# A change to a kernel

A Trainium2 kernel in raw Bass. Each change is traced through the code before it is run; then its result is given, and at the end why.

## The inputs

From the reference program:

~~~python
D_MODEL = 1024
BATCH = 1
SEQ = 512
DEPTH = 2
ATT_HEADS = 8
ATT_KV_HEADS = 2
HEAD_DIM = 64
IDX_HEADS = 8
IDX_DIM = 64
TOPK_MAX = 256
Q_BLOCK = 128
ROPE_THETA = 10000.0
RWKV_HEADS = 4
RWKV_HEAD = 64
RWKV_DECAY_LORA = 32
RWKV_A_LORA = 32
RWKV_MV_LORA = 32
RWKV_GATE_LORA = 64
RWKV_GN_EPS = 64e-5
GDN_HEADS = 4
GDN_HEAD = 64
GDN_CONV = 4
GDN_CHUNK = 64
D_FF = 2816
NORM_EPS = 1e-6
ATT_W = ATT_HEADS * HEAD_DIM
KV_W = ATT_KV_HEADS * HEAD_DIM
RWKV_W = RWKV_HEADS * RWKV_HEAD
GDN_W = GDN_HEADS * GDN_HEAD
MIX_W = ATT_W + RWKV_W + GDN_W
ATT_SPLITS = (ATT_W, KV_W, KV_W, IDX_HEADS * IDX_DIM, IDX_DIM, IDX_HEADS)
RWKV_SPLITS = (RWKV_W, RWKV_W, RWKV_W, RWKV_DECAY_LORA, RWKV_A_LORA, RWKV_GATE_LORA)
GDN_SPLITS = (GDN_W, GDN_W, GDN_W, GDN_W, GDN_HEADS, GDN_HEADS)
RWKV_IN = sum(RWKV_SPLITS)
GROUP_SPLITS = (sum(ATT_SPLITS), RWKV_IN, sum(GDN_SPLITS))
IN_W = sum(GROUP_SPLITS)
GRID_W = 64
CTX_LEN = 256
N_EVEN = (DEPTH + 1) // 2
N_ODD = DEPTH // 2
def setup_inputs(seed=0):
    out = dict(first_inputs(seed))
    for name, value in second_inputs(seed + 1).items():
        if name != "x":
            out[name + "_2"] = value
    return out
def setup_inputs(seed=0):
    import zlib
    import numpy as np
    out = dict(_drawn_inputs(seed))
    spreads = {}
    factors = {'att_q_norm': 8.0,
     'att_k_norm': 8.0,
     'rwkv_a0': 3.08,
     'rwkv_gn_w': 5.625,
     'rwkv_gn_b': 5.206,
     'rwkv_v0': 8.0,
     'rwkv_v_down': 7.233,
     'rwkv_v_up': 7.099,
     'gdn_o_norm': 4.679,
     'ctx_2': 6.401,
     'ada_b_2': 2.751,
     'norm1_g_2': 2.783,
     'norm2_g_2': 4.311,
     'q_norm_g_2': 8.0,
     'kv_norm_g_2': 8.0,
     'q_gain_2': 8.0,
     'k_gain_2': 8.0}
    for name, (base, spread) in spreads.items():
        noise = np.random.default_rng([zlib.crc32(name.encode()), seed]).standard_normal(out[name].shape)
        drawn = base * np.exp(spread * noise) if base else spread * noise
        out[name] = __import__('jax').numpy.asarray(drawn.astype(out[name].dtype))
    for name, factor in factors.items():
        out[name] = (out[name] * factor).astype(out[name].dtype)
    return out
~~~

## The kernel

This version passes the check below. Parts that the changes do not touch are left out, as marked.

~~~python
from contextlib import ExitStack
import numpy as np
import concourse.bass as bass
from concourse import mybir
P = 128
T = 512
D = 1024
KD = D // P
FF = 2816
NF = FF // P
DEPTH = 2
TB = T // P
# ... lines 13 to 18 left out
FFN_ORDER = (7, 4, 5, 6, 0, 1, 2, 3)
# ... lines 20 to 28 left out
PHASES = []
# ... lines 30 to 61 left out
CONSTS = [("ident", P), ("ones", P), ("ones_head", P), ("rot", P), ("cos", T), ("sin", T), ("strict", P), ("incl", P),
# ... lines 63 to 74 left out
EPS_NORM, EPS_L2, EPS_GN, EPS_ONE = range(4)
# ... lines 76 to 82 left out
def build_program(nc, io, out):
    run = [n for n, _ in PHASES]
    stream_tiles = N_SLOTS
    with ExitStack() as ctx:
        def sb(name, shape, dt=F32):
            return ctx.enter_context(nc.sbuf_tensor(name, shape, dt))
        S = {}
# ... lines 90 to 138 left out
        mem = sb("mem", [P, 48, T])
        ps = ctx.enter_context(nc.psum_tensor("ps", [P, 8, T], F32))
        def const(name, lo=0, n=P):
            return consts[:, CONST_AT[name] + lo:CONST_AT[name] + lo + n]
# ... lines 143 to 149 left out
        def eps(which):
            return const("eps", which, 1)
# ... lines 152 to 159 left out
        def rec_out(m):
            if m < 7:
                return rw[:, m, 1:T + 1]
            if m < 13:
# ... lines 164 to 170 stand in the diff
            return slice(n * P, (n + 1) * P)
        def by_block(ap):
            return ap.rearrange("p c (n t) -> p c n t", t=P)
# ... lines 174 to 211 left out
        def raw_parts(name):
            if RAW[name].startswith("ffn"):
# ... lines 214 to 217 left out
        def raw_order(name):
            return FFN_ORDER if RAW[name].startswith("ffn") else tuple(range(KD))
        def raw_gain(name, k):
# ... lines 221 to 223 left out
            return param("ffn_g" if name.startswith("ffn") else "mix_g", KD * n + k)
        def raw_rstd(name):
            return mem[:, 27 if name.startswith("ffn") else 47, :]
        ATT_ORDER = (0, 3, 2, 1)
# ... lines 228 to 247 left out
        ITEMS = [(n, c, hh) for n in ATT_ORDER for c in range(4) for hh in range(2)]
        def probs_unit(i):
            return core_mem[:, S_P + i, :] if i < 2 else sq[:, i - 2, :]
        N_PAIRS = len(ITEMS) // 2
# ... lines 252 to 281 left out
        def units_before(u, first):
            return sum(v not in UNITS_LAST for v in range(first, u + 1))
# ... lines 284 to 323 left out
        sem("basics_loaded", "consts_loaded", "w_hi_ready", "w_lo_ready", "w_used", "out_stored")
        sem("sq_ready", "ss_ready", "std_ready", "rtok_ready", "rstd_ready", "hf_ready", "h_hi_ready", "h_ready", "x_ready")
# ... lines 326 to 330 left out
        sem("proj_out", "rot_ready", "roped", "head_sq", "head_sum", "head_std", "head_inv", "head_spread", "head_done")
        sem("wi_ready", "v_ready", "v_out", "index_ready", "relu_ready", "score_added", "bonus_taken")
        sem("s_ready", "max_ready", "p_ready", "p_turned", "pt_out", "pv_done", "o_taken", "ot_ready", "y_att_out")
        sem("shifted", "lora_in", "lora_ready", "gates_ready", "decay_in", "decay_ready", "kk_in", "vf_moved", "vd_ready", "vd_out",
            "vu_ready", "v_gate", "bonus_in", "bonus_sum", "rwkv_ready", "turned", "turned_out")
        sem("conv_ready", "sp_in", "sp_ln", "g_ready", "beta_ready", "g_turned", "g_taken", "spread_taken", "eg_ready", "dt_ready",
            "kd_ready", "gdn_ready")
# ... lines 338 to 346 left out
        def _(sp):
# ... lines 348 to 350 left out
            sp.dma_start(x[:, 0:half, :], x_t[:, 0:half, :]).then_inc(x_loaded[0], 16)
            sp.dma_start(consts[:, 0:first], io["consts"][:, 0:first]).then_inc(S["basics_loaded"], 16)
            levels, merge = CONST_AT["levels"], CONST_AT["levels"] + SMALL_LEVEL * P
            sp.dma_start(consts[:, last:levels], io["consts"][:, last:levels]).then_inc(S["basics_loaded"], 16)
            sp.dma_start(params[:, :], io["params"]).then_inc(S["basics_loaded"], 16)
            sp.dma_start(x[:, half:, :], x_t[:, half:, :]).then_inc(x_loaded[1], 16)
            for s in range(RING):
                sp.dma_start(w_raw[:, s, :], io["tiles"][s]).then_inc(w_loaded[s], 16)
            sp.dma_start(consts[:, first:last], io["consts"][:, first:last]).then_inc(S["consts_loaded"], 16)
            sp.dma_start(consts[:, levels:], io["consts"][:, merge:merge + P]).then_inc(S["consts_loaded"], 16)
            sp.dma_start(lora[:, :, :], io["lora"].rearrange("l p n -> p l n")).then_inc(S["consts_loaded"], 16)
            sp.dma_start(v_down[:, :, :], io["v_down"].rearrange("(c p) n -> p c n", p=P)).then_inc(S["consts_loaded"], 16)
            sp.dma_start(v_up[:, :], io["v_up"]).then_inc(S["consts_loaded"], 16)
            base = BASE["mla_in"]
            reordered = [base + p for p in range(len(MLA_ORDER)) if MLA_ORDER[p] != p]
            def load_tile(t, skipped=0):
                sp.wait_ge(S["w_used"], t + 1 - RING)
                tile = base + MLA_ORDER[t - base] if t in reordered else t + skipped
                sp.dma_start(w_raw[:, t % RING, :], io["tiles"][tile]).then_inc(w_loaded[t % RING], 16)
            def load_tiles(start, stop, skipped=0):
# ... lines 371 to 373 left out
                with sp.Fori(whole.start, whole.stop) as i:
                    for r in range(RING):
                        sp.wait_ge(S["w_used"], RING * i + (r + 1 - RING))
                        sp.dma_start(w_raw[:, r, :], io["tiles"][RING * i + (r + skipped)]).then_inc(w_loaded[r], 16)
                for t in range(RING * whole.stop, stop):
                    load_tile(t, skipped)
            def spread_gates(l):
                sp.wait_ge(S["beta_ready"], l + 1)
                sp.dma_start(gates[0], mem[ROW_B:ROW_B + 4, U_MISC, :]).then_inc(S["gates_moved"], 16)
                sp.wait_ge(S["gates_moved"], 32 * l + 16)
                sp.wait_ge(S["bonus_sum"], l + 1)
                for h in range(4):
                    sp.dma_start(core_mem[HD * (h % 2):HD * (h % 2) + HD, R_SQ + h // 2, :], gates[0, h].partition_broadcast(HD)).then_inc(S["beta_spread"], 16)
                sp.wait_ge(S["g_ready"], l + 1)
                sp.dma_start(gates[1], soft).then_inc(S["gates_moved"], 16)
                sp.wait_ge(S["gates_moved"], 32 * l + 32)
                sp.wait_ge(S["bonus_taken"], l + 1)
                for h in range(4):
                    sp.dma_start(sil[HD * (h % 2):HD * (h % 2) + HD, h // 2, :], gates[1, h].partition_broadcast(HD)).then_inc(S["g_spread"], 16)
                sp.wait_ge(S["conv_ready"], l + 1)
                for h in range(4):
                    sp.dma_start(mem[:, 20:24, blk(2 * (h % 2) + h // 2)], gates[1, h].rearrange("(n t) -> n t", t=P).partition_broadcast(P)).then_inc(S["dt_spread"], 16)
            def load_half_tiles(t, tile, part):
                sp.wait_ge(S["w_used"], t + 1 - RING)
                half = D // 2
                sp.dma_start(w_raw[:, t % RING, :].rearrange("p (k c) -> p k c", k=2),
                             io["tiles"][tile:tile + 2, :, half * part:half * part + half].rearrange("k p c -> p k c")).then_inc(w_loaded[t % RING], 16)
            start = RING
            for l in range(DEPTH):
                mix = BASE[f"mix_out{l}"]
# ... lines 404 to 411 left out
            load_tiles(start, reordered[0])
            for t in reordered:
                load_tile(t)
            sines = BASE["dft_time"] + 1
# ... lines 416 to 425 stand in the diff
                pool.wait_ge(S["w_hi_ready"], count)
                for at in range(0, D, D // 4):
                    part = slice(at, at + D // 4)
# ... lines 429 to 449 left out
        def _(act):
            seen = {}
            def due(name, n=1):
                seen[name] = seen.get(name, 0) + n
                return seen[name]
# ... lines 455 to 463 left out
            def square_x(n, k, updates):
                if updates:
                    act.wait_ge(S["x_ready"], KD * (updates - 1) + n + 1)
# ... lines 467 to 480 left out
            def norm_raw(name, updates):
# ... lines 482 to 488 left out
                nc.scalar.activation(rtok[:, :], ps[:, 7, 0:TB], ACT.Sqrt, scale=1.0 / D, bias=eps(EPS_NORM)).then_inc(S["std_ready"], 1)
                for t in seen.pop("late_tiles"):
                    round_tile(t)
                if name.startswith("ffn") and int(name[-1]) < 4:
                    load_cond(int(name[-1]))
                if name.startswith("ffn"):
                    load_silu()
                in_place = RAW[name].startswith("ffn")
                for n, k in enumerate(order):
# ... lines 498 to 507 left out
            def norm_x(order, updates, between=None, shift=None):
# ... lines 509 to 515 left out
                nc.scalar.activation(rtok[:, :], ps[:, 7, 0:TB], ACT.Sqrt, scale=1.0 / D, bias=eps(EPS_NORM)).then_inc(S["std_ready"], 1)
# ... lines 517 to 529 left out
            def round_h(chunks, shift=None):
                for n, k in enumerate(chunks):
# ... lines 532 to 539 left out
            def load_cond(n):
                for c, row in enumerate(cond_rows(n)):
# ... lines 542 to 548 left out
            def ffn(n, order, updates, shift=None):
# ... lines 550 to 592 left out
                if n < 2 * DEPTH + 1:
# ... lines 594 to 596 left out
                    for c in range(KD // 2):
                        square_x(c, FFN_ORDER[c], updates + 1)
                    if after:
                        for c in range(KD // 2):
                            raise_raw(after, FFN_ORDER[c])
# ... lines 602 to 607 left out
            def head_roots(bank, chunks, scale, which_eps, column=0):
                act.wait_ge(S["head_sum"], due("head_sum"))
                at, n = 2 * TB * column, 2 * TB * chunks
                nc.scalar.activation(head_tok[:, at:at + n], ps[:, bank, at:at + n], ACT.Sqrt, scale=scale, bias=eps(which_eps)).then_inc(S["head_std"], 1)
            def attention(l, order, updates):
# ... lines 613 to 623 left out
                for m in range(ATT_TILES):
# ... lines 625 to 629 left out
                    if U_K <= m < U_K + 5:
                        act.wait_ge(S["proj_out"], done)
                        nc.scalar.activation(mem[:, 33 + m - U_K, :], mem[:, m, :], ACT.Square).then_inc(S["head_sq"], 1)
# ... lines 633 to 635 left out
                for m in range(REC_TILES):
# ... lines 637 to 648 left out
                    if m == 1:
                        head_roots(4, 5, 1.0 / HD, EPS_NORM)
# ... lines 651 to 661 left out
                def meanwhile(i):
                    if i == 1:
                        act.wait_ge(S["kk_in"], l + 1)
                        nc.scalar.activation(core_mem[:, R_SQ:R_SQ + 2, :], core_mem[:, R_KK:R_KK + 2, :], ACT.Square).then_inc(S["head_sq"], 1)
# ... lines 666 to 670 left out
                    if i == 4:
                        head_roots(0, 2, 1.0, EPS_L2)
# ... lines 673 to 693 left out
                    if i in (25, 26):
                        c = i - 25
                        for n in range(TB):
                            at = ST_GLAST + TB * c + n
# ... lines 698 to 710 stand in the diff
                    act.dma_start(sil[:, :, :], v_first.rearrange("c p t -> p c t")).then_inc(S["vf_moved"], 16)
                i0 = seen.get("items", 0)
                for j in range(N_PAIRS + 1):
                    for i in (2 * j - 2, 2 * j - 1) if j else ():
                        w = (ITEMS[i][0] + 1) * P
                        act.wait_ge(S["p_turned"], i0 + i + 1)
                        if i >= 2:
                            act.wait_ge(S["pv_done"], i0 + i - 1)
                        nc.scalar.activation(core_mem[:, S_PT + i % 2, 0:w], ps[:, 4 + i % 2, 0:w], ACT.Copy).then_inc(S["pt_out"], 1)
                    for i in (2 * j, 2 * j + 1) if j < N_PAIRS else ():
                        p = probs_unit(i % 4)[:, 0:(ITEMS[i][0] + 1) * P]
                        act.wait_ge(S["max_ready"], i0 + i + 1)
# ... lines 723 to 726 left out
                due("items", len(ITEMS))
            def factors_out():
                act.wait_ge(S["ot_ready"], due("ot"))
                nc.scalar.activation(core_mem[:, S_OUT, :], ps[:, 4, :], ACT.Copy).then_inc(S["o_factor"], 1)
            def turn_out(dest):
                n = due("turned")
# ... lines 733 to 739 stand in the diff
                factors_out()
                act.wait_ge(S["rwkv_ready"], l + 1)
                nc.scalar.activation(mem[:, 37:39, :], core_mem[:, G_CONV + 4:G_CONV + 6, :], ACT.Silu).then_inc(S["conv_act_v"], 1)
# ... lines 743 to 745 left out
                act.wait_ge(S["kd_ready"], l + 1)
# ... lines 747 to 758 left out
            def core_step(l, n):
# ... lines 760 to 773 left out
                if n < TB:
                    for g in range(2):
# ... lines 776 to 778 left out
                        for q in range(2):
                            low, odd, compact_rows = slice(64 * q, 64 * q + 32), slice(64 * q + 32, 64 * q + 64), slice(32 * q, 32 * q + 32)
                            nc.scalar.activation(inv[odd, :, low], half_heads(0)[odd, :, compact_rows], ACT.Copy)
                            ins = nc.scalar.activation(inv_t[low, :, odd], half_heads(HALF)[compact_rows, :, compact_rows], ACT.Copy)
# ... lines 783 to 800 left out
            def post(l, updates):
                act.wait_ge(S["y_out"], TB * (l + 1))
                nc.scalar.activation(mem[:, U_KG:U_KG + 2, :], mem[:, 37:39, :], ACT.Square).then_inc(S["head_sq"], 1)
                act.wait_ge(S["centred"], l + 1)
                nc.scalar.activation(mem[:, 33:35, :], rw[:, 0:2, 1:T + 1], ACT.Square).then_inc(S["head_sq"], 1)
                base = BASE[f"mix_out{l}"]
                head_roots(4, 2, 1.0 / HD, EPS_NORM)
                round_tile(base + 4)
                head_roots(4, 2, 1.0 / HD, EPS_GN)
# ... lines 810 to 813 left out
                for k in range(KD - 1):
                    square_x(k, k, updates + 1)
                    raise_raw(RAW_NEXT[f"mix_out{l}"], k)
# ... lines 817 to 821 left out
            def mla(order, updates):
                base = BASE["mla_in"]
                def load_ctx():
                    act.wait_ge(S["x_ready"], KD * updates)
# ... lines 826 to 843 left out
                for p, m in enumerate(MLA_ORDER):
# ... lines 845 to 852 left out
                    if p == 2:
                        act.wait_ge(S["ctx_sum"], 1)
                        nc.scalar.activation(mem2[:, CTX_STD, 0:CTX], ps[:, 6, 0:CTX], ACT.Sqrt, scale=1.0 / D, bias=eps(EPS_NORM)).then_inc(S["ctx_std"], 1)
# ... lines 856 to 860 left out
                    if p == 10:
                        act.wait_ge(S["lat_sum"], 1)
                        nc.scalar.activation(lat_factor[:, 0:TB], ps[:, 3, 0:TB], ACT.Sqrt, scale=1.0 / 384, bias=eps(EPS_NORM))
                        nc.scalar.activation(lat_factor[:, TB:], ps[:, 3, TB:TB + KB], ACT.Sqrt, scale=1.0 / 256, bias=eps(EPS_NORM)).then_inc(S["lat_std"], 1)
# ... lines 865 to 910 left out
                i0 = seen["items"]
                scale = float(QKD ** -0.5)
                for i in range(32):
                    act.wait_ge(S["max_ready"], i0 + i + 1)
                    if i >= 2:
                        act.wait_ge(S["p_turned"], i0 + i - 1)
# ... lines 917 to 935 left out
            def fourier(order, updates):
# ... lines 937 to 943 left out
                nc.scalar.activation(rtok[:, :], ps[:, 7, 0:TB], ACT.Sqrt, scale=1.0 / D, bias=eps(EPS_NORM)).then_inc(S["std_ready"], 1)
# ... lines 945 to 984 left out
        def _(dve):
            seen = {}
            def due(name, n=1):
                seen[name] = seen.get(name, 0) + n
                return seen[name]
# ... lines 990 to 1046 left out
            def ffn(n, gain, shift, gate):
# ... lines 1048 to 1088 left out
                for half in (1, 0):
                    for d, k in enumerate(FFN_ORDER[4 - 4 * half:8 - 4 * half]):
# ... lines 1091 to 1094 left out
                        nc.vector.scalar_tensor_tensor(x[:, k, :], ps[:, k, :], gate(k), x[:, k, :], ALU.mult, ALU.add).then_inc(S["x_ready"], 1)
# ... lines 1096 to 1117 left out
            def head_inverse(chunks, count, column=0):
# ... lines 1119 to 1123 left out
                nc.vector.tensor_copy(wide, inv.unsqueeze(2).to_broadcast([P, n, HD])).then_inc(S["head_inv"], 1)
            def attention(l):
# ... lines 1126 to 1202 left out
                def meanwhile(i):
# ... lines 1204 to 1209 left out
                                ins = V.tensor_tensor_scan(mem[:, 4 + c, blk(n)], const("ones"), mem[:, c, blk(n)], 0.0, ALU.mult, ALU.add)
# ... lines 1211 to 1253 left out
                    if i == 17:
                        dve.wait_ge(S["bonus_sum"], l + 1)
                        V.tensor_tensor(mem[:, U_BONUS:U_BONUS + 2, :], ps[:, 0:2, :], v, ALU.mult).then_inc(S["bonus_taken"], 1)
# ... lines 1257 to 1275 left out
                    if i == 10:
# ... lines 1277 to 1279 left out
                        for n in range(TB):
                            ins = V.tensor_tensor_scan(soft[:, blk(n)], const("ones")[ROW_A:ROW_A + 4, :], s[:, blk(n)], 0.0, ALU.mult, ALU.add)
                        ins.then_inc(S["g_ready"], 1)
                    if i == 19:
                        dve.wait_ge(S["g_turned"], l + 1)
                        V.tensor_scalar(stat[:, ST_GNEG:ST_GNEG + 16], ps[:, 0, 0:16], -1.0, None, ALU.mult).then_inc(S["g_taken"], 1)
# ... lines 1286 to 1288 left out
                i0 = seen.get("items", 0)
                for j in range(N_PAIRS):
                    if j % 4 == 1 and j > 1:
                        factors(i0 + 2 * (j - 1))
                    if j % 4 == 3 and j > 3:
                        outputs(i0 + 2 * (j - 3))
                    for i in (2 * j, 2 * j + 1):
                        n = ITEMS[i][0]
                        w = (n + 1) * P
                        dve.wait_ge(S["s_ready"], i0 + i + 1)
                        if i0 + i >= 4:
                            dve.wait_ge(S["p_turned"], i0 + i - 3)
                        mask = const("causal_neg") if n == 0 else mem[:, 39 + n, 0:w]
                        V.tensor_tensor_reduce(probs_unit(i % 4)[:, 0:w], ps[:, 2 + i % 2, 0:w], mask, -HD ** -0.5, -NEG, ALU.add, ALU.min,
                                               stat[:, ST_MAX + i:ST_MAX + i + 1]).then_inc(S["max_ready"], 1)
# ... lines 1304 to 1306 left out
                factors(i0 + len(ITEMS))
                due("items", len(ITEMS))
                dve.wait_ge(S["dt_spread"], 64 * (l + 1))
                dve.wait_ge(S["g_taken"], l + 1)
                for n in range(TB):
                    for h in range(4):
                        at = ST_GNEG + 4 * n + h
                        block = mem[:, 20 + n, blk(2 * (h % 2) + h // 2)]
                        ins = V.scalar_tensor_tensor(block, block, stat[:, at:at + 1], const("decay_neg"), ALU.add, ALU.add)
# ... lines 1316 to 1331 left out
            def derive_masks():
# ... lines 1333 to 1335 left out
                V.tensor_reduce(EIGHTH, by_16(const("ident")), AX_X, ALU.add)
                V.tensor_reduce(QUARTER, const("ident").rearrange("p (q c) -> p q c", c=32), AX_X, ALU.add)
                link(V.tensor_reduce(EYE16, const("ident").rearrange("p (b c) -> p c b", c=16), AX_X, ALU.add))
                V.tensor_reduce(HALF32, EIGHTH.rearrange("p (q two) -> p two q", two=2), AX_X, ALU.add)
                link(V.tensor_tensor(by_16(temp), by_16(const("strict")), EIGHTH.unsqueeze(2).to_broadcast([P, 8, 16]), ALU.mult))
                link(V.tensor_reduce(BLOCK16, temp.rearrange("p (q c) -> p c q", c=32), AX_X, ALU.add))
            def recurrences(l):
                V = nc.vector
                q, k, eg = (mem[:, u:u + 2, :] for u in (U_QG, U_KG, 41))
                head_inverse(mem[:, U_NORMED + 2:U_NORMED + 4, :], 2, 2)
                head_inverse(mem[:, U_NORMED:U_NORMED + 2, :], 2)
                beta = core_mem[:, R_SQ:R_SQ + 2, :]
                dve.wait_ge(S["beta_spread"], 64 * (l + 1))
                for c in range(2):
                    dve.wait_ge(S["head_spread"], due("head_spread"))
                    link(V.tensor_tensor(k[:, c, :], k[:, c, :], ps[:, c, :], ALU.mult))
                    ins = V.tensor_tensor(mem[:, 39 + c, :], k[:, c, :], beta[:, c, :], ALU.mult)
# ... lines 1353 to 1359 stand in the diff
                dve.wait_ge(S["y_att_out"], TB * (l + 1))
                dve.wait_ge(S["conv_act_v"], l + 1)
                V.tensor_tensor(mem[:, 37:39, :], mem[:, 37:39, :], beta, ALU.mult).then_inc(S["head_done"], 1)
                small_blocks(l, 0)
# ... lines 1364 to 1372 left out
            def take_grams(l, n):
# ... lines 1374 to 1376 left out
                for g in range(2):
                    dve.wait_ge(S["gram_ready"], 2 * b + g + 1)
                    V.tensor_tensor(halves(lower[:, g, 0:HALF]), halves(ps[:, g, 0:HALF]), const("strict").unsqueeze(1).to_broadcast([P, 2, P]), ALU.mult)
# ... lines 1380 to 1399 left out
            def lower_corners(n):
                nc.vector.tensor_tensor(all_heads(core_mem[:, C_N:C_N + 2, :]), all_heads(lower_units(n)), const("levels").unsqueeze(1).to_broadcast([P, 8, P]), ALU.mult)
# ... lines 1402 to 1410 left out
            def core_step(l, n):
# ... lines 1412 to 1420 left out
                def a_grams():
                    pair = lambda ap: ap.rearrange("p (h t) -> p h t", h=2)
                    both = lambda mask: const(mask).unsqueeze(1).to_broadcast([P, 2, P])
# ... lines 1424 to 1433 left out
                def next_state():
                    pairs = lambda ap: ap.rearrange("p (c d) -> p c d", c=2)
                    own = const("ones_head")
# ... lines 1437 to 1447 left out
                if n + 1 < TB:
                    take_grams(l, n + 1)
                    small_blocks(l, n + 1)
# ... lines 1451 to 1457 stand in the diff
                    for k in range(4):
                        dve.wait_ge(S["h_hi_ready"], due("h_hi_ready"))
                        V.tensor_tensor(attended_lo[:, k, :], mem[:, U_Y + k, :], attended_hi[:, k, :].bitcast(F32), ALU.subtract).then_inc(S["h_ready"], 1)
# ... lines 1461 to 1470 left out
            def post(l):
# ... lines 1472 to 1475 left out
                head_inverse(mem[:, U_KG:U_KG + 2, :], 2)
# ... lines 1477 to 1485 left out
                link(V.tensor_tensor(y, y, mem[:, U_BONUS:U_BONUS + 2, :], ALU.add))
# ... lines 1487 to 1491 left out
                base = BASE[f"mix_out{l}"]
                for k in range(KD):
# ... lines 1494 to 1497 left out
                    V.tensor_tensor(x[:, k, :], x[:, k, :], ps[:, MIX_BANKS[k], :], ALU.add).then_inc(S["x_ready"], 1)
                    if k < KD - 1:
                        add_square(k)
                        lower_raw(RAW_NEXT[f"mix_out{l}"], k)
# ... lines 1502 to 1504 left out
            def add_gated(base, layer):
                for k in range(KD):
                    dve.wait_ge(S["w_used"], base + k + 1)
                    nc.vector.scalar_tensor_tensor(x[:, k, :], ps[:, (k - 1) % KD, :], ada_col(layer, 2, k), x[:, k, :], ALU.mult, ALU.add).then_inc(S["x_ready"], 1)
                    if k < KD - 1:
                        add_square(k)
            def mla():
# ... lines 1512 to 1570 left out
                for c, name in enumerate(("q_gain", "k_gain")):
# ... lines 1572 to 1613 left out
                i0 = seen["items"]
                scale = float(QKD ** -0.5)
                def turn_out(i):
                    dve.wait_ge(S["p_turned"], i0 + i + 1)
                    if i >= 2:
                        dve.wait_ge(S["pv_done"], i0 + i - i % 2)
                    V.tensor_copy(wide[i % 2], psf[:, 4 * T:4 * T + TK]).then_inc(S["pt_out"], 1)
                for i in range(34):
                    if i < 32:
                        at = 2 * (i % 2) * T
                        top1 = stat[:, ST_MAX + i:ST_MAX + i + 1]
                        dve.wait_ge(S["s_ready"], i0 + i + 1)
                        link(V.reduce_max(top1, psf[:, at:at + TK], AX_X))
                        V.tensor_scalar(top1, top1, -scale, None, ALU.mult).then_inc(S["max_ready"], 1)
# ... lines 1628 to 1651 left out
            def fourier():
# ... lines 1653 to 1661 left out
                for p, (g, n) in enumerate(FOLD_PAIRS):
                    far = ps[:, fold_banks(p)[1], :]
                    dve.wait_ge(S["raw_scaled"], sum(name.startswith("ffn") for name in RAW) + p + 1)
# ... lines 1665 to 1696 left out
        def _(pe):
            seen = {}
            def due(name, n=1):
                seen[name] = seen.get(name, 0) + n
                return seen[name]
# ... lines 1702 to 1734 left out
                    ins = nc.tensor.matmul(ps[:, 7, j:j + 1], square_slot(KD - 1)[:, j * P:(j + 1) * P], const("ones", 0, 1),
                                           start=False, stop=True, skip_group_check=True)
# ... lines 1737 to 1740 left out
                    nc.tensor.matmul(ps[:, 7, j:j + 1], square_sum[:, j * P:(j + 1) * P], const("ones", 0, 1),
                                     start=(j == 0), stop=False, skip_group_check=True)
# ... lines 1743 to 1748 left out
                    ins = nc.tensor.matmul(ps[:, 7, j * P:(j + 1) * P], rtok[:, j:j + 1].to_broadcast([P, P]), const("ident"), start=True, stop=True)
                ins.then_inc(S["rstd_ready"], 1)
            def raw_tiles(name):
                updaters = [n for n in run if n.startswith("ffn") or n.endswith("_out") or "mix_out" in n]
                banks = raw_banks(name)
                pe.wait_ge(S["x_ready"], KD * updaters.index(RAW[name]) + (3 if RAW[name].startswith("ffn") else KD - 1))
# ... lines 1755 to 1777 left out
            def ffn(n):
# ... lines 1779 to 1820 left out
            def head_sums(chunks, bank, column=0):
                for c, chunk in enumerate(chunks):
                    for n in range(TB):
                        at = 2 * TB * (column + c) + 2 * n
                        ins = nc.tensor.matmul(ps[:, bank, at:at + 2], chunk[:, blk(n)], const("ones_head")[:, 0:P:HD], start=True, stop=True)
                return ins
            def head_spread(chunk, bank):
                for n in range(TB):
                    ins = nc.tensor.matmul(ps[:, bank, blk(n)], chunk[:, blk(n)], const("ident"), start=True, stop=True)
                return ins
            def head_norms(chunks, sums, banks):
                pe.wait_ge(S["head_sq"], due("head_sq"))
                head_sums(chunks, sums).then_inc(S["head_sum"], 1)
                pe.wait_ge(S["head_inv"], due("head_inv"))
# ... lines 1835 to 1837 left out
            def mem_units(*units):
                return [mem[:, u, :] for u in units]
            def attention(l):
# ... lines 1841 to 1843 left out
                def rot(unit):
# ... lines 1845 to 1847 left out
                    nc.tensor.matmul(ps[:, 2 + r % 2, :], const("rot"), mem[:, unit, :], start=True, stop=True).then_inc(S["rot_ready"], 1)
                def head_sum(s):
                    pe.wait_ge(S["head_sq"], due("head_sq"))
                    return head_sums(mem_units(33 + s), 4, s)
# ... lines 1852 to 1865 left out
                for m in range(4, ATT_TILES):
                    pe.wait_ge(S["proj_out"], first + m - 1)
                    linear_tile(ps[:, m % 2, :], base + m)
                    if m == 4:
                        pe.wait_ge(S["raw_evened"], l + 1)
                        rot(U_KI)
                        for n in range(TB):
                            ins = nc.tensor.transpose(ps[:, 7, 8 * n:8 * n + 8], mem[ROW_WI:ROW_WI + 8, U_MISC, blk(n)], const("ident")[0:8, 0:8])
# ... lines 1874 to 1876 left out
                    if 8 <= m < 12:
                        head_sum(m - 8)
# ... lines 1879 to 1884 left out
                for m in range(REC_TILES):
                    pe.wait_ge(S["proj_out"], first + m - 1)
                    linear_tile(ps[:, m % 2, :], base + m)
                    if m == 0:
                        pe.wait_ge(S["proj_out"], first)
                        for n in range(TB):
                            ins = nc.tensor.transpose(ps[:, 7, blk(n)], mem[:, U_V, blk(n)], const("ident"))
# ... lines 1892 to 1895 left out
                    if m == 0:
                        head_sum(4).then_inc(S["head_sum"], 1)
                    if m == 6:
                        pe.wait_ge(S["relu_ready"], 2 * len(INDEX_PAIRS) * (l + 1))
                        pe.wait_ge(S["head_inv"], due("head_inv"))
# ... lines 1901 to 1918 left out
                def meanwhile(i):
                    squares_of_keys = [core_mem[:, R_SQ + c, :] for c in range(2)]
                    if i == 2:
                        pe.wait_ge(S["head_sq"], due("head_sq"))
                        head_sums(squares_of_keys, 0).then_inc(S["head_sum"], 1)
                    if i == 7:
                        pe.wait_ge(S["head_inv"], due("head_inv"))
# ... lines 1926 to 1938 left out
                        ins.then_inc(S["vu_ready"], 1)
                    if i == 18:
                        pe.wait_ge(S["g_ready"], l + 1)
                        pe.wait_ge(S["bonus_taken"], l + 1)
# ... lines 1943 to 1960 stand in the diff
                        if l > 0:
                            pe.wait_ge(S["v_gate"], 1)
                        pe.wait_ge(S["bonus_in"], l + 1)
                        for c in range(2):
                            ins = nc.tensor.matmul(ps[:, c, :], const("ones_head"), squares_of_keys[c], start=True, stop=True)
                        ins.then_inc(S["bonus_sum"], 1)
                i0 = seen.get("items", 0)
                pe.wait_ge(S["v_out"], l + 1)
                def scores(i):
                    n, c, hh = ITEMS[i]
# ... lines 1971 to 1973 left out
                def turn_probs(i):
                    pe.wait_ge(S["p_ready"], i0 + i + 1)
                    if i >= 2:
                        pe.wait_ge(S["pt_out"], i0 + i - 1)
                    if i % 8 == 4 and i > 8:
                        pe.wait_ge(S["o_factor"], i0 // 8 + i // 8)
                    for j in range(ITEMS[i][0] + 1):
                        ins = nc.tensor.transpose(ps[:, 4 + i % 2, blk(j)], probs_unit(i % 4)[:, blk(j)], const("ident"))
                    ins.then_inc(S["p_turned"], 1)
                def attend(i):
                    n, c, hh = ITEMS[i]
                    block = i // 8
                    pe.wait_ge(S["pt_out"], i0 + i + 1)
                    if i % 8 == 0 and block >= 2:
                        pe.wait_ge(S["y_att_out"], i0 // 8 + block - 1)
# ... lines 1989 to 1992 left out
                for j in range(N_PAIRS + 2):
                    if j < N_PAIRS:
                        if j:
                            pe.wait_ge(S["max_ready"], i0 + 2 * j)
                        scores(2 * j)
                        scores(2 * j + 1)
                    if j == N_PAIRS + 1:
                        spread_factors(i0 + len(ITEMS) - 1)
# ... lines 2001 to 2006 left out
                    if j % 4 == 2 and j > 2:
                        spread_factors(i0 + 2 * j - 1)
                    meanwhile(2 * j)
                    meanwhile(2 * j + 1)
                due("items", len(ITEMS))
            def spread_factors(items):
# ... lines 2013 to 2015 left out
                for c in range(4):
                    ins = nc.tensor.transpose(ps[:, 4, blk(c)], core_mem[:, S_OUT, blk(c)], const("ident"))
                ins.then_inc(S["ot_ready"], 1)
            def turn(src, bank):
                for n in range(TB):
                    ins = nc.tensor.transpose(ps[:, bank, blk(n)], src[:, blk(n)], const("ident"))
                ins.then_inc(S["turned"], 1)
# ... lines 2023 to 2036 stand in the diff
                    if at == 6:
                        pe.wait_ge(S["head_done"], due("head_done"))
                    if at == 8:
                        pe.wait_ge(S["kd_ready"], l + 1)
# ... lines 2041 to 2046 left out
            def grams(banks, ready, pairs, n):
                for x, (left, right) in enumerate(pairs):
                    for c in range(2):
                        for hh, bank in enumerate(banks):
# ... lines 2051 to 2054 left out
            def lower_grams(l, n):
                ap, nb = (lambda c: mem[:, 46 + c, :]), (lambda c: mem[:, 7 + c, :])
                kg, kb = (lambda c: mem[:, U_KG + c, :]), (lambda c: mem[:, 39 + c, :])
                grams((0, 1), "gram_ready", ((nb, ap), (kg, kb)), n)
            def core_step(l, n):
# ... lines 2060 to 2066 stand in the diff
                last = n - 1
                tm = lambda u, hh: mem[:, u, last * P + HD * hh:last * P + HD * hh + HD]
                both = lambda u: mem[:, u, blk(last)]
                slot = lambda ru, hh, j: ru[:, P * j + HD * hh:P * j + HD * hh + HD]
# ... lines 2071 to 2105 left out
                def right_sides():
                    if n == 1:
                        pe.wait_ge(S["gdn_ready"], l + 1)
# ... lines 2109 to 2116 left out
                    for c in range(2):
                        nc.tensor.matmul(ps[:, 6, blk(2 + c)], kbe(c)[:, blk(last)], state[:, 2 + c, :], start=True, stop=False)
                        ins = nc.tensor.matmul(ps[:, 6, blk(2 + c)], const("ident"), both(vb_t[c]), start=False, stop=True)
# ... lines 2120 to 2127 left out
                def outputs():
                    pe.wait_ge(S["u_out"], b)
                    out_y = lambda bank, c, rows: ps[rows, bank + 4 * c, 0:P]
                    for c in range(2):
                        nc.tensor.matmul(out_y(2, c, slice(0, P)), state[:, c, :], rt(c)[:, blk(last)], start=True, stop=False)
                        nc.tensor.matmul(out_y(3, c, slice(0, P)), state[:, 2 + c, :], qe(c)[:, blk(last)], start=True, stop=False)
# ... lines 2134 to 2176 left out
            def post(l):
                base = BASE[f"mix_out{l}"]
# ... lines 2179 to 2192 left out
                def spread(units):
                    pe.wait_ge(S["head_inv"], due("head_inv"))
# ... lines 2195 to 2197 left out
                def sums(units):
                    pe.wait_ge(S["head_sq"], due("head_sq"))
                    head_sums(mem_units(*units), 4).then_inc(S["head_sum"], 1)
# ... lines 2201 to 2238 left out
            def mla():
# ... lines 2240 to 2242 left out
                for p, m in enumerate(MLA_ORDER):
# ... lines 2244 to 2246 left out
                    if p == 3:
                        pe.wait_ge(S["ctx_added"], 1)
                        nc.tensor.matmul(ps[:, 6, 0:CTX], const("ones"), ctx_sq[:, 0, :], start=True, stop=True).then_inc(S["ctx_sum"], 1)
# ... lines 2250 to 2269 left out
                            ins = nc.tensor.matmul(ps[:, 3, at:at + 1], chunk, const("ones", 0, 1), start=True, stop=True)
# ... lines 2271 to 2326 left out
                            ins = nc.tensor.transpose(ps[0:QKD, 4 + slot % 4, blk(h)], unit_tokens(u)[:, 4 * x + h, :], const("ident"))
# ... lines 2328 to 2342 left out
                i0, blocks = seen["items"], seen["ot"]
                def scores(i):
                    n, h = items[i]
                    if i >= 2:
                        pe.wait_ge(S["p_ready"], i0 + i - 1)
# ... lines 2348 to 2350 left out
                def turn_probs(i):
                    pe.wait_ge(S["p_ready"], i0 + i + 1)
                    if i:
                        pe.wait_ge(S["pt_out"], i0 + i)
                    for j in range(6):
                        ins = nc.tensor.transpose(psf[:, 4 * T + j * P:4 * T + (j + 1) * P], probs[i % 2][:, blk(j)], const("ident"))
                    ins.then_inc(S["p_turned"], 1)
                def attend_pair(p):
                    block, c = divmod(p, 4)
                    pe.wait_ge(S["pt_out"], i0 + 2 * p + 2)
# ... lines 2361 to 2387 left out
                        ins = nc.tensor.matmul(bank[HD * hh:HD * hh + HD, blk(c)], head, const("ident"), start=True, stop=True, skip_group_check=True)
                ins.then_inc(S["ot_ready"], 1)
            def fourier():
                updated = KD * [n for n in run if n.startswith("ffn") or n.endswith("_out") or "mix_out" in n].index("ffn4")
# ... lines 2392 to 2394 left out
                pe.wait_ge(S["x_ready"], updated + 3)
# ... lines 2396 to 2410 left out
                for p, (g, n) in enumerate(FOLD_PAIRS):
# ... lines 2412 to 2415 left out
                    if p in (1, 2):
                        pe.wait_ge(S["x_ready"], updated + (6, 8)[p - 1])
# ... lines 2418 to 2446 left out
                                    nc.tensor.matmul(out[:, 0:1], shift_sum[:, P * (c % 2):P * (c % 2) + P], const("ident")[0:KD // 2, g:g + 1],
                                                     start=False, stop=False, skip_group_check=True)
# ... lines 2449 to 2473 left out
    both = np.stack([g, u], 1).reshape(2 * NF, P, TILE)
    d = down.reshape(NF // 2, 2, P, 2, 4 * P).transpose(3, 0, 2, 1, 4)[::-1].reshape(NF, P, TILE)
    return [both, d]
def _mix_in_columns():
    zero = [3280]
    run = lambda at, n: list(range(at, at + n))
# ... lines 2480 to 2489 left out
def _tile_stream(a):
# ... lines 2491 to 2499 left out
    run = lambda at, n: list(range(at, at + n))
# ... lines 2501 to 2601 left out
    out = nc.dram_tensor("out_t", (D, T), F32, kind="ExternalOutput").ap()
# ... lines 2603 to 2605 left out
~~~

## The check

Each version is built for the chip and then run in the instruction-level simulator with its race detector on. The run must end, and the outputs must be finite and agree with the reference within bounds. A version can fail by a data race, a semaphore race, a deadlock, NaN or inf, wrong values, a read of memory that it has not written, or a refusal by the build. The simulator fills memory that was never written with NaN and refuses most reads of bytes that still belong to an earlier tile. The race detector takes semaphore waits and drains, with what follows from them, as order. Queue order serves between TensorE's matmuls and transposes, except in the row-tile case below; on another engine it does not order a compute instruction's write after an earlier compute instruction's read, whatever the distance. It also counts as data races, when nothing orders them, two engines on one PSUM bank and 32-partition quadrant, reads included; two matmuls from different row tiles of one tiling mode into one bank and quadrant; and two Pool instructions in which different Q7 cores both read or both write the same 16 partitions, the cores being counted from each operand's start partition. A wait on an engine's compute instruction covers its earlier compute instructions. Most reads of SBUF or PSUM bytes last written under another tensor's name are refused, padding included.

## Change 1, to the kernel above

~~~diff
--- before.py
+++ after.py
@@ -164,7 +164,7 @@
                 return cv[:, m - 7, 3:T + 3]
             return mem[:, U_Z + m - 13, :]
         soft = mem[ROW_A:ROW_A + 4, 19, :]
-        U_QG, U_KG, U_BONUS, U_DELTA, U_NORMED = 33, 9, 35, 0, 2
+        U_QG, U_KG, U_KD, U_BONUS, U_DELTA, U_NORMED = 33, 24, 9, 35, 0, 2
         def turn_bank(n):
             return 6 + n % 2
         def blk(n):
@@ -416,10 +416,17 @@
             load_tiles(reordered[-1] + 1, sines)
             load_tile(sines, 1)
             load_tiles(sines + 1, stream_tiles, SKIPPED["dft_time"])
-            sp.wait_ge(S["x_ready"], KD * sum(n.startswith("ffn") or n.endswith("_out") or "mix_out" in n for n in run))
-            sp.dma_start(out.rearrange("(k p) t -> p k t", p=P), x[:, :, :]).then_inc(S["out_stored"], 16)
+            updated = KD * sum(n.startswith("ffn") or n.endswith("_out") or "mix_out" in n for n in run)
+            out_t = out.rearrange("(k p) t -> p k t", p=P)
+            first_half, last_half = FFN_ORDER[0:KD // 2], FFN_ORDER[KD // 2:]
+            low, high = min(first_half), max(first_half) + 1
+            sp.wait_ge(S["x_ready"], updated - KD // 2)
+            sp.dma_start(out_t[:, low:high, :], x[:, low:high, :]).then_inc(S["out_stored"], 16)
+            for d, k in enumerate(last_half):
+                sp.wait_ge(S["x_ready"], updated - KD // 2 + d + 1)
+                sp.dma_start(out_t[:, k, :], x[:, k, :]).then_inc(S["out_stored"], 16)
             sp.wait_ge(S["vf_moved"], 16)
-            sp.wait_ge(S["out_stored"], 16)
+            sp.wait_ge(S["out_stored"], 16 * (1 + KD // 2))
         @block.gpsimd
         def _(pool):
             def low_part(s, count):
@@ -698,13 +705,15 @@
                             ins = nc.scalar.activation(mem[:, U_DELTA + c, blk(n)], sil[:, c, blk(n)], ACT.Exp, scale=-1.0, bias=stat[:, at:at + 1])
                         if c:
                             ins.then_inc(S["eg_ready"], 1)
-                    if i == 31:
+                    if i == 28:
                         act.wait_ge(S["conv_ready"], l + 1)
                         for at, unit in ((2, U_KG), (0, U_QG)):
                             link(nc.scalar.activation(mem[:, unit:unit + 2, :], core_mem[:, G_CONV + at:G_CONV + at + 2, :], ACT.Silu))
                             nc.scalar.activation(mem[:, U_NORMED + at:U_NORMED + at + 2, :], mem[:, unit:unit + 2, :], ACT.Square).then_inc(S["head_sq"], 1)
+                    if i == 31:
                         load_sqrt()
-                        head_roots(2, 2, 1.0, EPS_NORM, 2)
+                        head_roots(1, 2, 1.0, EPS_NORM, 2)
+                        head_roots(1, 2, 1.0, EPS_NORM)
                 due("proj_out", REC_TILES)
                 if l > 0:
                     act.wait_ge(S["vf_moved"], 16)
@@ -733,7 +742,6 @@
                 act.wait_ge(S["turned"], n)
                 nc.scalar.activation(dest, ps[:, turn_bank(n), :], ACT.Copy).then_inc(S["turned_out"], 1)
             def recurrences(l, updates):
-                head_roots(3, 2, 1.0, EPS_NORM)
                 act.wait_ge(S["spread_taken"], 3 * l + 2)
                 nc.scalar.activation(mem[:, 20:24, :], mem[:, 20:24, :], ACT.Exp).then_inc(S["dt_ready"], 1)
                 load_silu()
@@ -1353,7 +1361,7 @@
                 ins.then_inc(S["spread_taken"], 1)
                 dve.wait_ge(S["eg_ready"], 2 * l + 2)
                 V.tensor_copy(block_columns(ST_EGL), by_block(eg)[:, :, :, P - 1])
-                V.tensor_tensor(mem[:, 24:26, :], k, mem[:, U_DELTA:U_DELTA + 2, :], ALU.mult).then_inc(S["kd_ready"], 1)
+                V.tensor_tensor(mem[:, U_KD:U_KD + 2, :], k, mem[:, U_DELTA:U_DELTA + 2, :], ALU.mult).then_inc(S["kd_ready"], 1)
                 dve.wait_ge(S["dt_ready"], l + 1)
                 take_grams(l, 0)
                 outputs(TB * 8 * (l + 1))
@@ -1451,7 +1459,7 @@
                 if n == 0:
                     dve.wait_ge(S["turned"], 10 * (l + 1))
                     V.tensor_tensor(mem[:, 37:39, :], mem[:, U_QG:U_QG + 2, :], mem[:, 41:43, :], ALU.mult)
-                    V.scalar_tensor_tensor(mem[:, 24:26, :], mem[:, 39:41, :], -1.0, mem[:, 41:43, :], ALU.mult, ALU.mult).then_inc(S["gdn_ready"], 1)
+                    V.scalar_tensor_tensor(mem[:, U_KD:U_KD + 2, :], mem[:, 39:41, :], -1.0, mem[:, 41:43, :], ALU.mult, ALU.mult).then_inc(S["gdn_ready"], 1)
                 if n:
                     a_grams()
                 if n == TB:
@@ -1943,18 +1951,14 @@
                         for n in range(TB):
                             ins = nc.tensor.transpose(ps[:, 0, 4 * n:4 * n + 4], soft[:, blk(n)], const("ident", ROW_A, 4)[rows, :])
                         ins.then_inc(S["g_turned"], 1)
+                    if i == 31:
+                        pe.wait_ge(S["g_taken"], l + 1)
+                        for at in (2, 0):
+                            pe.wait_ge(S["head_sq"], due("head_sq"))
+                            head_sums(mem_units(U_NORMED + at, U_NORMED + at + 1), 1, at).then_inc(S["head_sum"], 1)
                     if i == 33:
-                        pe.wait_ge(S["max_ready"], i0 + len(ITEMS))
-                        pe.wait_ge(S["g_taken"], l + 1)
-                        for _ in range(10):
-                            nc.tensor.matmul(ps[:, 1, 0:P], const("ident"), const("ones"), start=True, stop=True)
-                        for at, bank in ((2, 2), (0, 3)):
-                            pe.wait_ge(S["head_sq"], due("head_sq"))
-                            head_sums(mem_units(U_NORMED + at, U_NORMED + at + 1), bank, at).then_inc(S["head_sum"], 1)
-                        for _ in range(5):
-                            nc.tensor.matmul(ps[:, 1, 0:P], const("ident"), const("ones"), start=True, stop=True)
-                        pe.wait_ge(S["head_inv"], due("head_inv"))
                         for c in range(2):
+                            pe.wait_ge(S["head_inv"], due("head_inv"))
                             head_spread(mem[:, U_NORMED + 2 + c, :], c).then_inc(S["head_spread"], 1)
                     if i == 16:
                         pe.wait_ge(S["head_done"], due("head_done"))
@@ -2023,14 +2027,13 @@
             def recurrences(l):
                 pe.wait_ge(S["spread_taken"], 3 * l + 3)
                 lower_grams(l, 0)
-                pe.wait_ge(S["head_inv"], due("head_inv"))
                 for c in range(2):
                     ins = head_spread(mem[:, U_NORMED + c, :], 2 + c)
                 ins.then_inc(S["head_spread"], 1)
                 due("head_done")
                 pe.wait_ge(S["y_att_out"], TB * (l + 1))
                 for at, src in enumerate((*(rw[:, c, 1:] for c in (4, 5, 2, 3)), mem[:, 7, :], mem[:, 8, :],
-                                          mem[:, 37, :], mem[:, 38, :], mem[:, 24, :], mem[:, 25, :])):
+                                          mem[:, 37, :], mem[:, 38, :], mem[:, U_KD, :], mem[:, U_KD + 1, :])):
                     n = due("turn")
                     if n > 2:
                         pe.wait_ge(S["turned_out"], n - 2)
@@ -2060,7 +2063,7 @@
                 ap, nb = (lambda c: mem[:, 46 + c, :]), (lambda c: mem[:, 7 + c, :])
                 rt, kt = (lambda c: rw[:, c, 1:T + 1]), (lambda c: rw[:, 2 + c, 1:T + 1])
                 kg, qg = (lambda c: mem[:, U_KG + c, :]), (lambda c: mem[:, U_QG + c, :])
-                qe, kbe = (lambda c: mem[:, 37 + c, :]), (lambda c: mem[:, 24 + c, :])
+                qe, kbe = (lambda c: mem[:, 37 + c, :]), (lambda c: mem[:, U_KD + c, :])
                 nb_t, kt_t, v_t, vb_t, kd_t = (0, 1), (4, 5), (2, 3), (26, 19), (45, 6)
                 b = TB * l + n
                 cm = core_mem
~~~

### Trace

1. The hunks in order.
 - Names: `U_KG` goes from 9 to 24, and `U_KD = 9` is new (mem units 24, 25 and 9, 10).
 - Output store: one DMA becomes one of four chunks plus four single ones. It uses `x_ready` and `out_stored`; the final wait is 16 * (1 + 4) = 80.
 - ACT meanwhile: the Silu and Square pair moves from i == 31 to i == 28. At i == 31 two `head_roots` read bank 1, columns 2 and 0, where banks 2 and 3 were read before.
 - ACT recurrences: the second `head_roots` is removed.
 - DVE: the kd product and the -kb*eg product go to `U_KD`.
 - PE meanwhile: at i == 31 there is a `g_taken` wait, then two `head_sums` into bank 1. At i == 33 the dummy matmuls and the `max_ready` wait go, and `head_inv` is awaited once per chunk.
 - PE recurrences: a `head_inv` wait is removed; the turn list and `kbe` use `U_KD`.

2. Output store. `FFN_ORDER` = (7, 4, 5, 6, 0, 1, 2, 3), so `first_half` spans low 4 to high 8 and `last_half` is 0, 1, 2, 3. Does `x_ready` climb in that order? DVE runs `for half in (1, 0)` over `FFN_ORDER[4 - 4 * half:8 - 4 * half]`, which is entries 0..3 and then 4..7, each update carrying `.then_inc(S["x_ready"], 1)`. At `updated - 4` chunks 7, 4, 5, 6 are written; d = 0 waits `updated - 3` for chunk 0, and d = 3 waits `updated` for chunk 3. Five DMAs of 16 give 80, and only the full total is awaited. This closes.

3. Unit renaming. KG is written at 24, 25 by ACT and read through `U_KG` by DVE's `k`, by `lower_grams` (`kg`) and by `core_step`. KD is written at 9, 10 by DVE, after `k` is ready and `eg_ready` has been awaited, then turned by PE after `kd_ready`. The -kb*eg product overwrites 9, 10 after `dve.wait_ge(S["turned"], 10 * (l + 1))`, so all ten turns have finished reading. `kbe` reads `U_KD` after `gdn_ready`. `vb_t = (26, 19)` is clear of 9, 10, 24 and 25, and `nb` uses 7, 8. Units 20:24, filled by the `dt_spread` DMA, stop at 23. Whether an earlier attention user still holds 24, 25 at i = 28 lies in lines left out. Printed lines show no conflict.

4. `head_inv` and `head_spread` counts. DVE recurrences issue `head_inverse(... 2, 2)` and then `head_inverse(... 2)`, two increments, before the first `head_spread` wait. PE now takes both at i == 33: chunk 0 after the first, chunk 1 after the second. The removed wait in PE recurrences is the same second one, already consumed. Does PE hang at i == 33? Both `head_roots` stand at ACT's i == 31, both sums at PE's i == 31, and DVE needs no PE work from beyond i == 33 in printed lines before the second inverse. The old PE also waited there for the first inverse. No cycle appears.

5. Moving the squares to i == 28. ACT waits `conv_ready` three steps earlier. DVE's item i needs only `p_turned` of i - 3, so DVE can run a little ahead of ACT. The line raising `conv_ready` is left out, so its exact step is unknown, and no printed line makes a cycle.

6. Bank 1 before i == 31. Its last printed reader is DVE at i == 17, `ps[:, 0:2, :]`, raising `bonus_taken`. PE waits for that at i == 18, and `g_taken` covers the bank 0 read. Entry into bank 1 is ordered. The dropped `max_ready` wait protected banks 2 and 3, which are no longer touched here.

7. The two sums inside bank 1. PE runs, for at = 2: wait `head_sq`, then `head_sums(mem_units(...), 1, at).then_inc(S["head_sum"], 1)`. With `at = 2 * TB * (column + c) + 2 * n`, column 2 writes bank 1 columns 16..31. Call its increment value k. Then for at = 0 PE waits the next `head_sq` and writes columns 0..15 of the same bank, over all 128 partitions since each transposed block has 128 output rows.
 ACT runs `head_roots(1, 2, 1.0, EPS_NORM, 2)`: it waits `head_sum` at k and reads `ps[:, 1, 16:32]` with Sqrt; then it waits k + 1 and reads `ps[:, 1, 0:16]`.

8. Does anything order ACT's first Sqrt against PE's second group of eight matmuls? PE's only wait between the groups is `head_sq`. The increment it needs comes from the second Square in ACT's i == 28 block, which stands before `load_sqrt()` and both `head_roots` on ACT's queue. That wait therefore gives Square before matmul and nothing about Sqrt. In the other direction, ACT's first Sqrt waits only for k, which the first group raises, so the second group may still be running. ACT's `head_std` increment is awaited by DVE, and DVE's `head_inv` reaches PE only at i == 33, after both sums. So the pair is unordered both ways.

9. The columns are disjoint, 0..15 against 16..31. Does that save it? The Trainium skill's PSUM page says a TensorE write and a ScalarE read collide on bank and 32-partition quadrant whatever the address, and the check counts reads as well. Bank 1, all four quadrants, PE writing and ACT reading: a conflict. The old code gave the groups separate banks, `((2, 2), (0, 3))`, so ACT read bank 2 while PE wrote bank 3. Elsewhere several sums share bank 4, but the five in attention raise `head_sum` once, on `head_sum(4)`, after all are written.

10. The second Sqrt against chunk 1's spread into bank 1: PE waits for the second `head_inv`, which DVE raises after `head_std` of the second Sqrt. Ordered. The spread into bank 0 touches a different bank from either Sqrt. DVE's multiply by `ps[:, 0, :]` while PE writes bank 1 also uses separate banks.

11. Weighing: output counts, renaming and semaphore totals close on printed lines, apart from the unseen users of units 24, 25. The fault with a full path is step 8, present in every layer and not dependent on values: PE's second `head_sums` into bank 1 beside ACT's first Sqrt from bank 1, with no semaphore between. A race over PSUM is the expected first report; some doubt remains about left-out lines.

Verdict before the run: it fails with a data race (chance of passing: 10 in 100).

### Result

The version failed with a data race.

~~~text
PsumBankConflict: PSUM bank conflict (core 0): Activation READ(ps) and the earlier PE WRITE(ps) both use PSUM bank 1, partitions 0-31, and nothing orders them: the earlier instruction is PE instruction #2574 and engine Activation is only synchronized with PE instructions through #2566.
Prior Instruction I-9864 :  PE Matmult out=[dt.float32@ps_set+526:[[4096, 128], [1, 2]]] in=[dt.float32@consts_set+256:[[2948, 128], [64, 2]], dt.float32@mem_set+1920:[[24576, 128], [1, 128]]] start_tensor_calc=True stop_tensor_calc=True tile_size=(128, 128) tile_position=(0, 0)  update:S[head_sum]++1
Current Instruction I-1134 : ACT Activation wait:S[head_sum]>=3 out=[dt.float32@head_tok_set+16:[[96, 128], [1, 16]]] in=[dt.float32@ps_set+528:[[4096, 128], [1, 16]], dt.float32@consts_set+2816:[[2948, 128], [1, 1]], 1, 0] func=ActivationFunctionType.Sqrt  update:S[head_std]++1
~~~

## Trying a fix

Steps 7 to 9 found it: #2574, at 526, is the second group's last matmul; Activation, reading from 528, is ordered only through #2566, eight earlier. Giving the groups separate banks is one cure. Bank 0 for column 2 also keeps each later spread behind its own bank's Sqrt.

~~~diff
--- before.py
+++ after.py
@@ -713,5 +713,5 @@
                     if i == 31:
                         load_sqrt()
-                        head_roots(1, 2, 1.0, EPS_NORM, 2)
+                        head_roots(0, 2, 1.0, EPS_NORM, 2)
                         head_roots(1, 2, 1.0, EPS_NORM)
                 due("proj_out", REC_TILES)
@@ -1954,7 +1954,7 @@
                     if i == 31:
                         pe.wait_ge(S["g_taken"], l + 1)
-                        for at in (2, 0):
+                        for at, bank in ((2, 0), (0, 1)):
                             pe.wait_ge(S["head_sq"], due("head_sq"))
-                            head_sums(mem_units(U_NORMED + at, U_NORMED + at + 1), 1, at).then_inc(S["head_sum"], 1)
+                            head_sums(mem_units(U_NORMED + at, U_NORMED + at + 1), bank, at).then_inc(S["head_sum"], 1)
                     if i == 33:
                         for c in range(2):
~~~

The first Sqrt reads bank 0 while PE fills bank 1. Bank 0 is free at i == 31 through `g_taken`. Spread 0 waits for the first `head_inv`, hence the first Sqrt; spread 1 waits for the second. All semaphore counts stay. The remaining risk is a fault hidden behind this one, such as a left-out user of units 9, 10, 24 or 25, or of bank 0; it is the smaller weight. Chance of passing: 84 in 100.

The patched version passed the check.

The pass confirms that separate banks cure the reported race; the patched version was not run on a chip. No wait was added, and the second group may still overlap the first Sqrt. Given up is the packing of both groups into bank 1. That each spread follows its own bank's Sqrt rests on the `head_std` wait inside `head_inverse`, a left-out line, and the absence of another bank 0 user before `i == 31` on others.

## Why change 1 failed

The deciding rule, in the check and on the Trainium skill's PSUM page, goes by bank and quadrant, not by address. Before the change, banks 2 and 3 kept PE's second group away from ACT's first read. The page says such an overlap raises a hardware error and corrupts reads, so a run on the chip can end with an error and wrong values (not run).

The trace in hindsight. The decisive reasoning is steps 7 to 9. One step is false: step 5 says DVE's item i "needs only `p_turned` of i - 3", but it first waits `s_ready` at `i0 + i + 1`. The fault does not turn on it. Steps 8 and 10 took the `head_std` wait inside `head_inverse` from left-out lines. The patched version keeps the renamed units, the early squares and the split store, which settles the doubts of steps 3 and 5 for the check. No second fault was named.

To carry over. When results that had separate PSUM banks are packed into one, check each TensorE write to that bank and quadrant, including a later group in other columns: either the reader must be ordered after the write, or the write after the read.
